# A change to a kernel

A Trainium2 kernel in raw Bass. Each change is traced through the code before it is run; then its result is given, and at the end why.

## The inputs

From the reference program:

~~~python
D_MODEL = 1024
BATCH = 1
SEQ = 256
DEPTH = 1
N_MEM = 256
HEAD_DIM = 64
N_GMLP_GROUPS = 6
N_FOX_HEADS = 6
N_MEM_HEADS = 4
D_GMLP = N_GMLP_GROUPS * HEAD_DIM
D_FOX = N_FOX_HEADS * HEAD_DIM
D_MEMQ = N_MEM_HEADS * HEAD_DIM
D_MIX = D_GMLP + D_FOX + D_MEMQ
D_IN = 2 * D_GMLP + 3 * D_FOX + N_FOX_HEADS + D_MEMQ
CHUNK = 128
Q_BLOCK = 128
D_FF = 4 * D_MODEL
RMS_EPS = 1e-6
NEG_INF = -1e30
DEPTH_2 = 2
N_MIXERS = 2
A_HEADS = 16
A_KV_HEADS = 2
A_HEAD_DIM = 64
WINDOW = 128
BLOCK = 128
NUM_BUCKETS = 32
MAX_DISTANCE = 128
B_HEADS = 16
Q_LORA = 256
KV_LORA = 128
QK_NOPE = 64
QK_ROPE = 32
V_DIM = 64
ROPE_BASE = 10000.0
D_FF_2 = 2816
EPS = 1e-6
NEG = -1e30
N_A_LAYERS = (DEPTH_2 + 1) // 2
N_B_LAYERS = DEPTH_2 // 2
A_IN_COLS = (A_HEADS + 2 * A_KV_HEADS) * A_HEAD_DIM
B_IN_COLS = Q_LORA + KV_LORA + QK_ROPE
_drawn_inputs = setup_inputs
def setup_inputs(seed=0):
    out = dict(first_inputs(seed))
    for name, value in second_inputs(seed + 1).items():
        if name != "x":
            out[name + "_2"] = value
    return out
def setup_inputs(seed=0):
    import zlib
    import numpy as np
    out = dict(_drawn_inputs(seed))
    spreads = {}
    factors = {'norm_mem': 8.0,
     'gmlp_v_norm': 3.056,
     'ffn_norm1_2': 3.314,
     'mix_norm_2': 3.024,
     'ffn_norm2_2': 3.421,
     'a_q_gain_2': 8.0,
     'a_k_gain_2': 8.0,
     'a_sinks_2': 4.31,
     'b_q_norm_2': 8.0,
     'b_kv_norm_2': 5.047,
     'b_q_gain_2': 8.0,
     'b_k_gain_2': 8.0}
    for name, (base, spread) in spreads.items():
        noise = np.random.default_rng([zlib.crc32(name.encode()), seed]).standard_normal(out[name].shape)
        drawn = base * np.exp(spread * noise) if base else spread * noise
        out[name] = __import__('jax').numpy.asarray(drawn.astype(out[name].dtype))
    for name, factor in factors.items():
        out[name] = (out[name] * factor).astype(out[name].dtype)
    return out
~~~

## The kernel

This version passes the check below. Parts that the changes do not touch are left out, as marked.

~~~python
import math
from contextlib import ExitStack
import concourse.bass as bass
from concourse import mybir
F32 = mybir.dt.float32
F32R = mybir.dt.float32r
I32 = mybir.dt.int32
ALU = mybir.AluOpType
ACT = mybir.ActivationFunctionType
AX = mybir.AxisListType
P = 128
TT = 2
TOK = TT * P
# ... lines 14 to 22 left out
def build(nc, i, out):
# ... lines 24 to 83 left out
    with ExitStack() as ctx:
# ... lines 85 to 105 left out
        ident = sb("ident", [P, P])
        tri = sb("tri", [P, 3 * P])
# ... lines 108 to 113 left out
        ps = ctx.enter_context(nc.psum_tensor("ps", [P, 8, 512], F32))
# ... lines 115 to 138 left out
        x_ready = sem("x_ready")
# ... lines 140 to 163 left out
        def load(b, source=None, turn=0):
            if b >= RAW:
                nc.sync.wait_ge(lo_ready, b - RAW + 1 + RAW * turn)
            source = blocks[b] if source is None else source
            nc.sync.dma_start(view(raw, b % RAW, shape(b)), source).then_inc(landed[b % RAW], 16)
# ... lines 169 to 177 left out
                nc.scalar.wait_ge(block_used, max(b - RING + 1, min(b - 1, 2)) + RAW * turn)
            nc.scalar.wait_ge(landed[b % RAW], 16 * (b // RAW + 1) + 16 * turn)
            n = size(b)
            nc.scalar.copy(w_hi[:, place(b), 0:n], raw[:, b % RAW, 0:n]).then_inc(hi_ready, 1)
        def split_block(b, turn=0):
            if b >= NB:
                return
            nc.vector.wait_ge(hi_ready, b + 1 + RAW * turn)
            n = size(b)
            nc.vector.tensor_tensor(w_lo[:, place(b), 0:n], raw[:, b % RAW, 0:n],
                                    w_hi[:, place(b), 0:n].bitcast(F32), ALU.subtract).then_inc(lo_ready, 1)
        QUARTERS = 4
        def split_quarter(b, quarter):
            if quarter == 0:
                nc.vector.wait_ge(hi_ready, b + 1)
            n = size(b) // QUARTERS
            cols = slice(quarter * n, (quarter + 1) * n)
            last = nc.vector.tensor_tensor(w_lo[:, place(b), cols], raw[:, b % RAW, cols],
# ... lines 196 to 201 stand in the diff
            return nc.tensor.matmul(to, still[1], moving[0], start=False, stop=stop, skip_group_check=True)
        def tokens(k):
            return h_hi[:, k, :], h_lo[:, k, :]
        def features_out(b, to, turn=0, wait_h=None, of=tokens):
            nc.tensor.wait_ge(lo_ready, b + 1 + RAW * turn)
            hi, lo = parts(b)
            k_n, cols = shape(b)
            for f in range(cols // P):
                for k in range(k_n):
                    if wait_h is not None and f == 0 and k % 2 == 0:
                        nc.tensor.wait_ge(h_lo_ready, wait_h + k // 2 + 1)
                    last = product(to(f), (hi[:, k, f * P:(f + 1) * P], lo[:, k, f * P:(f + 1) * P]),
                                   of(k), k == 0, k == k_n - 1)
            last.then_inc(block_used, 1)
        def wide_features_out(b, bank, turn=0, wait_h=None):
            nc.tensor.wait_ge(lo_ready, b + 1 + RAW * turn)
            hi, lo = parts(b)
            for f in range(2):
                for k in range(KD):
                    if wait_h is not None and f == 0 and k % 2 == 0:
                        nc.tensor.wait_ge(h_lo_ready, wait_h + k // 2 + 1)
                    nc.tensor.matmul(ps[:, bank + f, :], hi[:, k, f * P:(f + 1) * P], h_both[:, k, :, :].rearrange("p a b -> p (a b)"),
                                     start=k == 0, stop=False, skip_group_check=True)
                    last = nc.tensor.matmul(ps[:, bank + f, 0:TOK], lo[:, k, f * P:(f + 1) * P], h_both[:, k, 0, :],
                                            start=False, stop=k == KD - 1, skip_group_check=True)
            last.then_inc(block_used, 1)
        def sum_halves(to, bank):
            return nc.vector.tensor_reduce(to.rearrange("p (f t) -> p f t", f=2),
                                           ps[:, bank:bank + 2, :].rearrange("p f (h t) -> p f t h", h=2), AX.X, ALU.add)
        def tokens_out(b, to, turn=0, wait_h=None, h0=0, wait_k=None, half_done=None, before=None, half_count=1, of=tokens):
# ... lines 232 to 235 left out
            for t in order:
                if before and t == order[1]:
                    before()
                for c in range(0, cols, 512):
                    w = min(512, cols - c)
                    for k in range(k_n):
# ... lines 242 to 245 left out
                        last = product(to(t, c, w), [part[:, t * P:(t + 1) * P] for part in of(h0 + k)],
# ... lines 247 to 250 left out
        def tokens_half(b, half, bank, wait_h=None):
# ... lines 252 to 254 left out
            for t in range(TT):
                for k in range(k_n):
# ... lines 257 to 259 left out
                    last = product(ps[:, bank + t, 0:cols], [part[:, t * P:(t + 1) * P] for part in tokens(h)], (hi[:, k, :], lo[:, k, :]),
                                   h == 0, h == KD - 1)
            last.then_inc(block_used, 1)
        def y_bank(r, t):
            return (6, 0)[t] if STAGES[r][0] == "M" else 4 + 2 * t
        def turn_bank(n):
            return 2 if n in (2, 5, 8) else 0
# ... lines 267 to 272 left out
        def tile_squares(n, t, source):
            junk_free()
            squares["h"] += 1
            nc.scalar.activation(junk, source[:, t, :], ACT.Square,
                                 accum_out=sums[:, 2 * n + t:2 * n + t + 1]).then_inc(sumsq_ready, 1)
        def norm_scalar_sums(n, source, ready):
            for t in range(TT):
                ready(nc.scalar, t)
                tile_squares(n, t, source)
        def rsqrt_pool(to, sums_of, count, done, eps=EPS, negate=False):
            n = sums_of.shape[1]
            pool_then(nc.gpsimd.tensor_scalar(to, sums_of, 1.0 / count, eps, ALU.mult, ALU.add))
            last = nc.gpsimd.tensor_tensor(to, to, halves[:, 0:n], ALU.pow)
            if negate:
                pool_then(last)
                last = nc.gpsimd.tensor_scalar(to, to, -1.0, None, ALU.mult)
# ... lines 289 to 298 left out
                rsqrt_pool(rstd[:, c:c + 1], sums[:, c:c + 1], D, y_rstd)
        def norm_vector_diag(n):
            for t in range(TT):
                c = 2 * n + t
                nc.vector.wait_ge(norm_rstd, c + 1)
                if t == 0:
                    if n:
                        nc.vector.wait_ge(h_psum, 4 * n)
                    else:
                        nc.vector.wait_ge(tables_ready, 1)
                nc.vector.tensor_scalar(diag[:, t, :], ident[:, :], rstd[:, c:c + 1], None, ALU.mult).then_inc(diag_ready, 1)
        def norm_tensor_turn(n, source):
            for t in range(TT):
                nc.tensor.wait_ge(diag_ready, 2 * n + t + 1)
                for k in range(KD):
                    col = (k % 2) * TOK + t * P
                    last = nc.tensor.matmul(ps[:, k // 2, col:col + P], source[:, t, k * P:(k + 1) * P], diag[:, t, :],
                                            start=True, stop=True, skip_group_check=True)
                    if t == TT - 1 and k % 2:
# ... lines 318 to 332 stand in the diff
        row_diag_ready = sem("row_diag_ready")
        row_psum = sem("row_psum")
        row_ready = sem("row_ready")
        row = sb("row", [P, TOK])
        y_scale = sb("y_scale", [P, TT])
        row_of_both = row[:, :].unsqueeze(1).to_broadcast([P, 2, TOK])
        def row_vector_diag(n):
            for t in range(TT):
                nc.vector.wait_ge(norm_rstd, 2 * n + t + 1)
                nc.vector.tensor_scalar(y_scale[:, t:t + 1], token_scale(n, t), 0.5, None, ALU.mult)
                last = nc.vector.tensor_scalar(diag[:, t, :], ident[:, :], token_scale(n, t), None, ALU.mult)
            last.then_inc(row_diag_ready, 1)
        def row_tensor(n):
            nc.tensor.wait_ge(row_diag_ready, FEED[n] + 1)
            for t in range(TT):
                last = nc.tensor.matmul(ps[:, 4, t * P:(t + 1) * P], tri[:, 2 * P:3 * P], diag[:, t, :], start=True, stop=True, skip_group_check=True)
            last.then_inc(row_psum, 1)
        def row_vector_copy(n):
            nc.vector.wait_ge(row_psum, FEED[n] + 1)
            nc.vector.tensor_copy(row[:, :], ps[:, 4, 0:TOK]).then_inc(row_ready, 1)
            nc.vector.wait_ge(row_ready, FEED[n] + 1)
        def times_row(to, source):
            return nc.vector.tensor_tensor(to.rearrange("p (f t) -> p f t", f=2), source.rearrange("p (f t) -> p f t", f=2),
# ... lines 356 to 363 left out
        def norm_scalar_round(n):
            for j in range(4):
                nc.scalar.wait_ge(h_psum, 4 * n + j + 1)
                for half in range(2):
                    k = 2 * j + half
                    last = nc.scalar.activation(norm_home(n, k)[0], ps[:, turn_bank(n) + j, half * TOK:(half + 1) * TOK], ACT.Copy, scale=norm_gain(n, k))
                last.then_inc(h_hi_ready, 1)
        def norm_vector_split(n):
            for j in range(4):
                nc.vector.wait_ge(h_hi_ready, 4 * n + j + 1)
                for half in range(2):
                    k = 2 * j + half
                    home_hi, home_lo = norm_home(n, k)
                    last = nc.vector.scalar_tensor_tensor(home_lo, ps[:, turn_bank(n) + j, half * TOK:(half + 1) * TOK], norm_gain(n, k),
                                                          home_hi.bitcast(F32), ALU.mult, ALU.subtract)
                last.then_inc(h_lo_ready, 1)
        def y_block(r):
            return [first["out"] + 3, first["F0"] + 2 * I0 - 1,
                    first.get("F1", 0) + 3 * I1 - 1, first.get("a_out", 0) + 3, first.get("F2", 0) + 3 * I1 - 1,
                    first.get("F3", 0) + 3 * I1 - 1, first.get("b_out", 0) + 3, first.get("F4", 0) + 3 * I1 - 1][r]
# ... lines 384 to 388 left out
        def add_scaled(r, scale):
            for t in range(TT):
                for half in range(2):
# ... lines 392 to 396 left out
                    nc.vector.scalar_tensor_tensor(x[:, t, cols], ps[:, y_bank(r, t) + half, :], y_scale[:, t:t + 1] if scale is None else scale,
                                                   x[:, t, cols], ALU.mult, ALU.add).then_inc(x_ready, 1)
        def add_normed_scalar(r, m):
            for t in range(TT):
# ... lines 401 to 403 left out
                nc.scalar.activation(junk, ps[:, y_bank(r, t):y_bank(r, t) + 2, :].rearrange("p b c -> p (b c)"), ACT.Square,
                                     accum_out=sums[:, 32 + 2 * m + t:33 + 2 * m + t]).then_inc(y_sumsq, 1)
        def add_normed_vector(r, m):
            nc.vector.wait_ge(post_gain_landed, 16 * (m + 1))
            for t in range(TT):
                nc.vector.wait_ge(y_sumsq, 2 * m + t + 1)
                dve_then(nc.vector.tensor_tensor(xn[:, t, :], ps[:, y_bank(r, t):y_bank(r, t) + 2, :].rearrange("p b c -> p (b c)"),
# ... lines 411 to 413 left out
                for half in range(2):
                    cols = slice(512 * half, 512 * half + 512)
                    nc.vector.scalar_tensor_tensor(x[:, t, cols], xn[:, t, cols], rstd[:, c:c + 1], x[:, t, cols],
                                                   ALU.mult, ALU.add).then_inc(x_ready, 1)
# ... lines 418 to 438 left out
        o_psum = sem("o_psum")
        o_hi_ready = sem("o_hi_ready")
        o_lo_ready = sem("o_lo_ready")
        class Head:
# ... lines 443 to 450 left out
            def weights(self, t):
                at = t * P if self.causal else t * TOK
                return self.prob[:, at:at + self.keys(t)]
        def scores_tensor(pair):
            e = pair[0].e
            if e >= 2:
                nc.tensor.wait_ge(negmax_ready, e)
            for h in pair:
                if h.wait_tensor:
                    h.wait_tensor()
            for t in range(TT):
                n = pair[0].keys(t)
                for h in pair:
                    last = nc.tensor.matmul(ps[:, h.e % 2, t * TOK:t * TOK + n], h.q(t), h.k(n), start=True, stop=True, skip_group_check=True)
                    if t == TT - 1:
                        last.then_inc(scores_psum, 1)
        def turn_tensor(pair):
            e = pair[0].e
            if e >= 2:
                nc.tensor.wait_ge(turned_ready, e)
            for h in pair:
                nc.tensor.wait_ge(prob_ready, h.e + 1)
# ... lines 473 to 479 stand in the diff
            n = e // 2
            nc.tensor.wait_ge(turned_ready, e + 2)
            if n >= 2:
                nc.tensor.wait_ge(o_lo_ready, n - 1)
            for s in range(TT):
                q0 = s * P if pair[0].causal else 0
                for h in pair:
                    last = nc.tensor.matmul(ps[h.row:h.row + HD, 4 + n % 2, q0:TOK], h.v(s), prob_t[:, h.e % 2, s * TOK:(s + 1) * TOK - q0],
                                            start=s == 0, stop=s == TT - 1, skip_group_check=True)
                    if s == TT - 1:
# ... lines 490 to 498 stand in the diff
                    between(n)
                if 2 <= n < len(pairs) + 2:
                    turn_tensor(pairs[n - 2])
                if n >= 3:
                    values_tensor(pairs[n - 3])
                if after:
                    after(n)
        def out_rows(r, b, tile, t, begin, end):
            nc.tensor.wait_ge(lo_ready, b + 1)
            hi, lo = parts(b)
            still = h_hi[:, tile, t * P:(t + 1) * P], h_lo[:, tile, t * P:(t + 1) * P]
            for half in range(2):
                cols = slice(half * 512, (half + 1) * 512)
                last = product(ps[:, y_bank(r, t) + half, :], still, (hi[:, tile % 2, cols], lo[:, tile % 2, cols]), begin, end)
                if end and (t, half) in ((0, 1), (1, 0)):
                    last.then_inc(y_tile, 1)
            return last
        def exp_scalar(h):
            e = h.e
            nc.scalar.wait_ge(negmax_ready, e + 1)
            for t in range(TT):
                last = nc.scalar.activation(h.weights(t), h.weights(t), ACT.Exp, scale=-1.0, bias=nmx[:, e % 4, t:t + 1],
# ... lines 521 to 534 left out
        def attention_scalar(heads, between=None):
            pairs = pairs_of(heads)
            for n in range(len(pairs) + 3):
                if between:
                    between(n)
# ... lines 540 to 547 left out
        def max_vector(h):
# ... lines 549 to 554 left out
            for t in range(TT):
                n = h.keys(t)
                last = nc.vector.tensor_tensor_reduce(h.weights(t), ps[:, e % 2, t * TOK:t * TOK + n],
# ... lines 558 to 560 left out
        def prob_vector(pair):
# ... lines 562 to 567 left out
            for h in pair:
                for t in range(TT):
                    last = nc.vector.tensor_scalar(h.weights(t), h.weights(t), rden[:, h.e % 4, t:t + 1], None, ALU.mult)
# ... lines 571 to 576 left out
        def attention_vector(heads, between=None):
            pairs = pairs_of(heads)
            for n in range(len(pairs) + 4):
                if between:
                    between(n)
# ... lines 582 to 596 left out
        ws = carve(5388, G, P)
        oa = carve(5388, TT, 384)
# ... lines 599 to 634 left out
        PROJ = [(km, first["kv"], 4, True), (vm, first["kv"] + 1, 5, False), (uv[:, :, 384:768], I_V, 6, False),
# ... lines 636 to 649 left out
        heads_m1 = [head_mem(h) for h in range(HM)] + [head_fox(h) for h in range(H1)]
        NBK, AH = 32, 16
# ... lines 652 to 692 left out
        def bias_tensor(c):
# ... lines 694 to 696 left out
            for half in range(2):
                to, marks = ps[:, 2 * (c % 2) + half, :], hot[c % 2][:, half * 512:(half + 1) * 512]
                nc.tensor.matmul(to, table_hi, marks, start=True, stop=False, skip_group_check=True)
                last = nc.tensor.matmul(to, table_lo, marks, start=False, stop=True, skip_group_check=True)
# ... lines 701 to 744 left out
        E_A = len(heads_m1)
        A_TURN_BANK = [0, 1, 2, 6, 7]
# ... lines 747 to 759 left out
        heads_a = [head_a(h) for h in range(AH)]
        BH, QK = 16, 96
        qb = carve(0, TT, BH * QK)
        kvb = carve(3072, TT, BH * P)
        qk_t = arena[0:QK, 7168:8192].rearrange("p (b c) -> p b c", b=2)
# ... lines 765 to 767 left out
        cn = arena[:, 9932:10700].rearrange("p (t c) -> p t c", t=TT)
        kc = scratch[:, :].rearrange("p (t h d) -> p t h d", t=TT, h=BH)
# ... lines 770 to 778 left out
        qb_col, kb_col = keep[0:QK, 512:513], keep[0:QK, 513:514]
# ... lines 780 to 808 left out
        kc_ready = sem("kc_ready")
        qk_psum = sem("qk_psum")
        qk_out = sem("qk_out")
        E_B = E_A + AH
        def head_b(h):
            def wait_tensor():
                nc.tensor.wait_ge(qk_out, h + 1)
            return Head(E_B + h, lambda t: qk_t[:, h % 2, t * P:(t + 1) * P], lambda n: qk_t[:, h % 2, TOK:TOK + n],
                        lambda s: kvb[:, s, h * P + HD:(h + 1) * P], lambda t: causal[:, 2 * P - t * P:3 * P],
                        lambda t: minus_rs_q[:, q_at(t, h):q_at(t, h) + 1], h // 2, (h % 2) * HD, prob_causal,
                        wait_tensor=wait_tensor, wait_vector={0: lambda: nc.vector.wait_ge(qk_rstd, 3), EARLY: lambda: nc.vector.wait_ge(qk_rstd, 4)}.get(h))
        heads_b = [head_b(h) for h in range(BH)]
        def turn_qk_tensor(h):
            if h >= BH:
                return
            if h >= 2:
                nc.tensor.wait_ge(qk_out, h - 1)
            if h == EARLY_KEYS:
                nc.tensor.wait_ge(kc_ready, 2 * TT)
# ... lines 828 to 835 stand in the diff
                return
            nc.scalar.wait_ge(qk_psum, h + 1)
            if h >= 2:
                nc.scalar.wait_ge(scores_psum, E_B + h - 1)
            nc.scalar.activation(qk_t[:, h % 2, 0:TOK], ps[0:QK, 6 + h % 2, 0:TOK], ACT.Copy, scale=qb_col)
            nc.scalar.activation(qk_t[:, h % 2, TOK:2 * TOK], ps[0:QK, 6 + h % 2, TOK:2 * TOK], ACT.Copy, scale=kb_col).then_inc(qk_out, 1)
        def rope_queries(engine, then, tiles, h0, h1, buffers, done):
            for t in tiles:
                q = qb[:, t, :].rearrange("p (h d) -> p h d", h=BH)
                q1, q2 = q[:, h0:h1, HD:HD + 16], q[:, h0:h1, HD + 16:QK]
                a, b = buffers
                def turn(name):
                    return rot[name][:, t, :].unsqueeze(1).to_broadcast([P, h1 - h0, 16])
                engine.tensor_tensor(a, q1, turn("q1s"), ALU.mult)
                engine.tensor_tensor(b, q2, turn("q2s"), ALU.mult)
                engine.tensor_tensor(q1, q1, turn("q1c"), ALU.mult)
                then(engine.tensor_tensor(q2, q2, turn("q2c"), ALU.mult))
                engine.tensor_tensor(q1, q1, b, ALU.subtract)
# ... lines 854 to 866 left out
        def hidden_bank(bank):
            return lambda f: ps[:, bank, f * TOK:(f + 1) * TOK]
# ... lines 869 to 1011 left out
        def _(pool):
            pool_then(nc.gpsimd.memset(ident[:, :], 1.0))
            pool_then(nc.gpsimd.affine_select(out=ident[:, :], in_=ident[:, :], compare_op=ALU.is_equal, fill=0.0,
                                              base=0, pattern=[[-1, P]], channel_multiplier=1))
            pool_then(nc.gpsimd.memset(tri[:, 0:P], 0.0))
            pool_then(nc.gpsimd.memset(tri[:, P:3 * P], 1.0))
            pool_then(nc.gpsimd.affine_select(out=tri[:, P:2 * P], in_=tri[:, P:2 * P], compare_op=ALU.is_ge, fill=0.0,
# ... lines 1019 to 1033 left out
            nc.gpsimd.affine_select(out=ws, in_=ws, compare_op=ALU.is_ge, fill=0.0,
# ... lines 1035 to 1057 left out
            if "MA" in STAGES:
                pool.wait_ge(x_ready, 4)
# ... lines 1060 to 1082 left out
            if "MB" in STAGES:
# ... lines 1084 to 1087 left out
                pool.wait_ge(x_ready, 16)
# ... lines 1089 to 1095 left out
                for t in range(TT):
                    pool.wait_ge(k_sums, t + 1)
                    rsqrt_pool(rs_k[:, t * BH:(t + 1) * BH], ss_k[:, t * BH:(t + 1) * BH], QK, qk_rstd)
# ... lines 1099 to 1106 left out
                rsqrt_pool(minus_rs_q[:, early], ss_q[:, early], 1, qk_rstd, eps=QK * EPS, negate=True)
                pool.wait_ge(q_sums, 2)
                late = slice(TT * EARLY, TT * BH)
                rsqrt_pool(minus_rs_q[:, late], ss_q[:, late], 1, qk_rstd, eps=QK * EPS, negate=True)
# ... lines 1111 to 1116 left out
        def _(sp):
# ... lines 1118 to 1120 left out
            for source in gain_sources:
                n = source.shape[0] * KD
                sp.dma_start(gain_rows[row:row + n, :], source.rearrange("a (k p) -> (a k) p", p=P)).then_inc(gain_landed, 16)
# ... lines 1124 to 1141 left out
            sp.dma_start(gq, i["b_q_gain_2"][0:1, :].to_broadcast([P, QK])).then_inc(pos_landed, 16)
            sp.dma_start(gk, i["b_k_gain_2"][0:1, :].to_broadcast([P, QK])).then_inc(pos_landed, 16)
            load(3)
            sp.dma_start(ws, i["gmlp_w_s"][0].rearrange("g t s -> t g s")).then_inc(small_landed, 16)
# ... lines 1146 to 1152 left out
            if "F0" in STAGES:
                relu_steps(sp, relu_load)
                load(b_down(I0 - 1))
                sp.wait_ge(x_ready, 4)
# ... lines 1157 to 1174 left out
            for t in range(TT):
                sp.wait_ge(x_ready, x_halves(len(STAGES) - 1, t, 1))
# ... lines 1177 to 1179 left out
        def _(scalar):
# ... lines 1181 to 1188 left out
            def project_out(p):
                to, b, bank, _ = PROJ[p]
                halves_of = p in PROJ_HALVES
                scalar.wait_ge(block_used, b + (2 if halves_of else 1))
                n = to.shape[2]
                source = ps[:, bank:bank + 2, 0:n] if halves_of else ps[:, bank, :].rearrange("p (a b) -> p a b", a=2)[:, :, 0:n]
                nc.scalar.copy(to, source).then_inc(proj_out, 1)
# ... lines 1196 to 1249 left out
            attention_scalar(heads_m1, gated_round)
# ... lines 1251 to 1253 left out
            def norm_scalar(n, r, late):
                scalar.wait_ge(x_ready, x_halves(r, 0, 1))
                tile_squares(n, 0, x)
                norm_scalar_round(n)
                scalar.wait_ge(x_ready, x_halves(r, 1, 1))
# ... lines 1259 to 1272 left out
            if "MA" in STAGES:
                norm_scalar(4, 2, late_block("F1"))
                def turned_a(p):
# ... lines 1276 to 1279 left out
                    to = qt_a[:, 2 * p - 2:2 * p, :] if p else kt_a[:, :, :]
                    nc.scalar.activation(to, ps[:, A_TURN_BANK[p], :].rearrange("p (k t) -> p k t", k=2), ACT.Copy,
# ... lines 1282 to 1289 left out
                for p in range(5):
                    b = first["a_in"] + p
                    scalar.wait_ge(block_used, b + 1)
                    to = qa[:, :, 256 * p - 256:256 * p] if p else kva
                    if p == 0:
                        scalar.wait_ge(norm_rstd, 10)
                    for t in range(TT):
                        last = nc.scalar.activation(to[:, t, :], ps[:, 4 + p % 4, 256 * t:256 * t + 256], ACT.Copy, scale=token_scale(4, t))
# ... lines 1298 to 1314 left out
                attention_scalar(heads_a, late_turned)
# ... lines 1316 to 1320 left out
            if "MB" in STAGES:
# ... lines 1322 to 1324 left out
                for p, (kinds, c0, w) in enumerate(((((2, 256, 384), (4, 384, 416)), 256, 160), (((0, 0, 256),), 0, 256))):
                    b = first["b_in"] + p
                    scalar.wait_ge(block_used, b + 1)
                    bank = ps[:, 4 + p, :].rearrange("p (t c) -> p t c", t=TT)
                    if p == 0:
                        scalar.wait_ge(norm_rstd, 16)
                    for t in range(TT):
                        last = nc.scalar.activation(cb[:, t, c0:c0 + w], bank[:, t, 0:w], ACT.Copy, scale=token_scale(7, t))
                    last.then_inc(c_out, 1)
                    for at, begin, end in kinds:
                        for t in range(TT):
# ... lines 1336 to 1338 left out
                            nc.scalar.activation(junk[:, begin:end], bank[:, t, begin - c0:end - c0], ACT.Square, scale=token_scale(7, t),
# ... lines 1340 to 1348 left out
                bank = ps[:, 0:4, :].rearrange("p b c -> p (b c)")
                nc.scalar.copy(kvb[:, 0, :], bank).then_inc(up_scalar, 1)
                nc.scalar.activation(kc[:, 0, :, 0:HD], heads_of(bank), ACT.Square).then_inc(k_squares, 1)
# ... lines 1352 to 1355 left out
                nc.scalar.activation(kc[:, 1, :, 0:HD], heads_of(kvb[:, 1, :]), ACT.Square).then_inc(k_squares, 1)
                for t in range(TT):
# ... lines 1358 to 1361 left out
                    bank = ps[:, 2 + 2 * t:4 + 2 * t, :].rearrange("p b c -> p (b c)")
                    nc.scalar.copy(qb[:, t, 0:1024], bank).then_inc(up_scalar, 1)
                    nc.scalar.activation(q_sq[t][:, 0:1024], bank, ACT.Square).then_inc(q_squares, 1)
                scalar.wait_ge(block_used, up + 3)
                nc.scalar.copy(qb[:, :, 1024:1536], ps[:, 0:2, :]).then_inc(up_scalar, 1)
# ... lines 1367 to 1375 left out
                def next_pair(n):
# ... lines 1377 to 1380 left out
                attention_scalar(heads_b, next_pair)
# ... lines 1382 to 1386 left out
        def _(vector):
# ... lines 1388 to 1410 left out
            def gelu_begin(n):
                vector.wait_ge(proj_out, 3 + n)
                source = gelu_of(n)
                dve_then(nc.vector.tensor_tensor(g1[n], source, source, ALU.mult))
                dve_then(nc.vector.tensor_scalar(g1[n], g1[n], 0.044715, 1.0, ALU.mult, ALU.add))
                nc.vector.tensor_tensor(g1[n], g1[n], source, ALU.mult).then_inc(gelu_in, 1)
            def gelu_end(n):
                vector.wait_ge(gelu_tanh, n + 1)
                source = gelu_of(n)
                dve_then(nc.vector.scalar_tensor_tensor(source, g1[n], 1.0, source, ALU.add, ALU.mult))
                dve_then(nc.vector.tensor_scalar(source, source, 0.5, None, ALU.mult))
# ... lines 1422 to 1482 left out
            def gated_split(n):
                if n == 1:
                    vector.wait_ge(mixed_psum, 1)
                    for t in range(TT):
                        for g in range(G):
                            c = slice(g * HD, (g + 1) * HD)
                            last = nc.vector.scalar_tensor_tensor(oa[:, t, c], ps[:, 6 + t, c], bs_t[:, g:g + 1], uv[:, t, c], ALU.add, ALU.mult)
                    last.then_inc(oa_ready, 1)
                if n == 3:
                    for a, (h, bank) in enumerate(((slice(0, 2), ps[:, 6, :]), (slice(2, 3), ps[:, 7, 0:256]))):
                        vector.wait_ge(oa_hi, a + 1)
                        nc.vector.tensor_tensor(h_lo[:, h, :], bank.rearrange("p (k t) -> p k t", t=TOK), h_hi[:, h, :].bitcast(F32),
# ... lines 1495 to 1499 left out
            attention_vector(heads_m1, gated_split)
# ... lines 1501 to 1522 left out
            if "MA" in STAGES:
# ... lines 1524 to 1560 left out
                attention_vector(heads_a, between_a)
# ... lines 1562 to 1566 left out
            if "MB" in STAGES:
                norm_vector(7, late_block("F3"))
                vector.wait_ge(b_small, 64)
                def latent(n, at, cols):
                    vector.wait_ge(c_rstd, n)
                    vector.wait_ge(c_out, n)
                    for t in range(TT):
                        last = nc.vector.scalar_tensor_tensor(cn[:, t, cols], cb[:, t, cols], rs_c[:, at + t:at + t + 1],
                                                              c_gain[:, cols], ALU.mult, ALU.mult)
                    last.then_inc(cn_ready, 1)
                def split_latent(n, h, bank):
                    vector.wait_ge(c_hi, n)
                    nc.vector.tensor_tensor(h_lo[:, h, :], bank.rearrange("p (k t) -> p k t", t=TOK), h_hi[:, h, :].bitcast(F32),
# ... lines 1580 to 1594 left out
                def key_sums(t):
                    vector.wait_ge(k_squares, t + 1)
                    of = ss_k[:, t * BH:(t + 1) * BH]
                    dve_then(nc.vector.tensor_reduce(of, kc[:, t, :, 0:HD], AX.X, ALU.add))
                    nc.vector.tensor_scalar(of, of, ss_c[:, 4 + t:5 + t], None, ALU.add).then_inc(k_sums, 1)
                def whole_keys(t, h0, h1):
# ... lines 1601 to 1606 left out
                    nc.vector.tensor_tensor(kc[:, t, h0:h1, 0:HD], kvb[:, t, :].rearrange("p (h c) -> p h c", h=BH)[:, h0:h1, 0:HD],
                                            rs.to_broadcast([P, h1 - h0, HD]), ALU.mult)
                    nc.vector.tensor_tensor(kc[:, t, h0:h1, HD:QK], cb[:, t, 384:416].unsqueeze(1).to_broadcast([P, h1 - h0, 32]),
                                            rs.to_broadcast([P, h1 - h0, 32]), ALU.mult).then_inc(kc_ready, 1)
                def query_sums(t, h0, h1):
                    return nc.vector.tensor_reduce(ss_q[:, q_at(t, h0):q_at(t, h0) + h1 - h0],
                                                   q_sq[t][:, h0 * QK:h1 * QK].rearrange("p (h d) -> p h d", d=QK), AX.X, ALU.add)
# ... lines 1614 to 1627 left out
                query_sums(1, 0, EARLY).then_inc(q_sums, 1)
                vector.wait_ge(q_squares, 4)
                for t in range(TT):
                    last = query_sums(t, EARLY, BH)
                last.then_inc(q_sums, 1)
                def between_vector(n):
                    if n < TT:
                        whole_keys(n, EARLY_KEYS, BH)
                    if 2 <= n < 8:
                        for q in (2 * n - 4, 2 * n - 3):
                            split_quarter(up + 3 + q // QUARTERS, q % QUARTERS)
                    if n == 10:
                        split_block(first["b_out"] + 3)
                attention_vector(heads_b, between_vector)
                split_block(first["b_out"] + 4)
                add_scaled(6, 1.0)
            if "F4" in STAGES:
                ffn_vector("F4", 8, 7, first["b_out"] + 6)
# ... lines 1646 to 1654 stand in the diff
                    tensor.wait_ge(proj_out, PROJ_FREE[p])
                if p in PROJ_HALVES:
                    for half in halves_now:
                        tokens_half(b + half, half, bank, wait_h=4 if p == 2 and half == 0 else None)
                elif features:
                    features_out(b, lambda f: ps[:, bank, f * TOK:(f + 1) * TOK], wait_h=0 if p == 0 else None, of=memory_tokens if p == 0 else tokens)
                else:
                    tokens_out(b, lambda t, c, w: ps[:, bank, t * TOK + c:t * TOK + c + w], of=memory_tokens)
            project(0)
            tensor.wait_ge(h_hi_ready, 4)
            tensor.wait_ge(h_lo_ready, 4)
            norm_tensor_turn(1, x)
            project(1)
            project(2)
            tensor.wait_ge(table_ready, 1)
            bias_tensor(0)
            project(3)
            bias_tensor(1)
            project(4, (0,))
            bias_tensor(2)
            project(4, (1,))
            bias_tensor(3)
            project(5)
            bias_tensor(4)
            project(6)
            bias_tensor(5)
            project(7)
            bias_tensor(6)
            tensor.wait_ge(lf_ready, 1)
            nc.tensor.matmul(ps[0:6, 7, 0:TOK], lf[:, 0, :], tri[:, P:3 * P], start=True, stop=False, skip_group_check=True)
            nc.tensor.matmul(ps[0:6, 7, 0:TOK], lf[:, 1, :], tri[:, 0:2 * P], start=False, stop=True, skip_group_check=True).then_inc(ct_psum, 1)
            project(8)
# ... lines 1687 to 1693 stand in the diff
            tensor.wait_ge(proj_out, 9)
            def gated_turn(n):
                if n == 0:
                    tensor.wait_ge(v_ready, 1)
                    tensor.wait_ge(ws_t_ready, 3)
                    tensor.wait_ge(nct_ready, 1)
                    for t in range(TT):
                        for g in range(G):
                            last = nc.tensor.matmul(ps[:, 6 + t, g * HD:(g + 1) * HD], ws_t[:, g, :], uv[:, t, 384 + g * HD:384 + (g + 1) * HD],
                                                    start=True, stop=True, skip_group_check=True)
                    last.then_inc(mixed_psum, 1)
                    tensor.wait_ge(bias_out, CHUNKS)
                if n == 2:
# ... lines 1707 to 1714 stand in the diff
                return out_rows(0, first["out"] + place // 2, tile, t, place == 0, place == KD - 1)
            def early_rows_m1(n):
                if n == 4:
                    tensor.wait_ge(oa_lo, 2)
                    out_m1(0, 0)
                    out_m1(1, 0)
                if n == 5:
                    tensor.wait_ge(negmax_ready, E_A)
                    out_m1(0, 1)
                    out_m1(1, 1).then_inc(block_used, 1)
                if n == 6:
# ... lines 1726 to 1732 stand in the diff
                out_m1(2, t)
            tensor.wait_ge(o_lo_ready, 3)
            for t in range(TT):
                last = out_m1(3, t)
            last.then_inc(block_used, 1)
            tensor.wait_ge(o_lo_ready, 4)
            for t in range(TT):
                out_m1(4, t)
            tensor.wait_ge(o_lo_ready, 5)
            for t in range(TT):
                last = out_m1(5, t)
            last.then_inc(block_used, 1)
            def out_pair(stage, pair, t):
                r, pairs_ahead = {"a_out": (3, 5), "b_out": (6, 13)}[stage]
                nc.tensor.wait_ge(o_lo_ready, pairs_ahead + pair + 1)
                last = out_rows(r, first[stage] + pair // 2, pair, t, pair == 0, pair == KD - 1)
                if pair % 2 and t == TT - 1:
                    last.then_inc(block_used, 1)
# ... lines 1751 to 1753 left out
                        out_pair(stage, pair, t)
            if "F0" in STAGES:
                plain_tensor_turn(2)
                relu_steps(tensor, relu_tensor)
                second_product("F0", b_down(I0 - 1), I0 - 1, (I0 - 1) % 3, False, True)
            def ffn_tensor(st, n):
                plain_tensor_turn(n)
                swiglu_steps(tensor, st, lambda st, s, turn=0: swiglu_tensor(st, n, s, turn))
                second_product(st, b_lower(st, I1 - 1), I1 - 1, (I1 - 1) % 2, False, True)
            if "F1" in STAGES:
                ffn_tensor("F1", 3)
            if "MA" in STAGES:
                plain_tensor_turn(4)
                def turn_a(p):
                    tensor.wait_ge(a_scaled, p + 1)
                    if p >= 3:
                        tensor.wait_ge(a_squares, p)
                    for k in range(2):
# ... lines 1772 to 1778 stand in the diff
                        tensor.wait_ge(a_squares, p - 3)
                    tokens_out(first["a_in"] + p, lambda t, c, w: ps[:, 4 + p % 4, t * TOK + c:t * TOK + c + w],
                               wait_h=16 if p == 0 else None, before=(lambda: scores_tensor(heads_a[0:2])) if p == 4 else None)
                    if p >= 2:
                        turn_a(p - 2)
                def late_turns(n):
                    if n == 1:
                        turn_a(3)
                        tensor.wait_ge(a_turned_out, 3)
                    if n == 4:
                        turn_a(4)
                def early_rows_a(n):
                    if n == 5:
                        tensor.wait_ge(a_turned_out, 5)
                        out_pair("a_out", 0, 0)
                    if n == 6:
                        out_pair("a_out", 1, 0)
                    if n == 7:
                        out_pair("a_out", 2, 0)
                    if n == 8:
                        tensor.wait_ge(negmax_ready, E_B)
                        out_pair("a_out", 0, 1)
                        out_pair("a_out", 1, 1)
                    if n == 9:
                        out_pair("a_out", 2, 1)
                        out_pair("a_out", 3, 0)
# ... lines 1805 to 1811 stand in the diff
                ffn_tensor("F3", 6)
            if "MB" in STAGES:
                plain_tensor_turn(7)
                for p in range(2):
                    tokens_out(first["b_in"] + p, lambda t, c, w: ps[:, 4 + p, t * TOK + c:t * TOK + c + w],
                               wait_h=28 if p == 0 else None)
                def turn_latent(n, chunks, bank):
                    tensor.wait_ge(cn_ready, n)
# ... lines 1820 to 1827 stand in the diff
                tokens_out(up, lambda t, c, w: ps[:, 4 * t + c // 512, 0:w], h0=2, half_done=up_half,
                           before=lambda: tensor.wait_ge(c_squares, 6))
                tensor.wait_ge(k_squares, 1)
                turn_latent(2, [0, 1], 0)
# ... lines 1832 to 1837 stand in the diff
                tensor.wait_ge(q_roped, 1)
                turn_qk_tensor(0)
                turn_qk_tensor(1)
                def next_pair(n):
                    turn_qk_tensor(2 * n + 2)
                    turn_qk_tensor(2 * n + 3)
                def early_rows_b(n):
                    if n == 7:
                        out_pair("b_out", 0, 0)
                        out_pair("b_out", 1, 0)
                    if n == 8:
                        tensor.wait_ge(negmax_ready, E_B + BH)
                        out_pair("b_out", 0, 1)
                        out_pair("b_out", 1, 1)
                    if n == 9:
                        out_pair("b_out", 2, 0)
                        out_pair("b_out", 2, 1)
                        out_pair("b_out", 3, 0)
# ... lines 1856 to 1862 stand in the diff
def kernel(**inputs):
    import numpy as np
    import concourse.bacc as bacc
    from concourse.bass_utils import run_bass_kernel_spmd
    nc = bacc.Bacc("TRN2", target_bir_lowering=False, num_devices=1)
    arrays, args = {}, {}
    for name, value in inputs.items():
        a = np.ascontiguousarray(value)
        arrays[f"in_{name}"] = a
        args[name] = nc.dram_tensor(f"in_{name}", a.shape, mybir.dt.from_np(a.dtype), kind="ExternalInput").ap()
    first_of = [-3.0e38] + [float(k if k <= 16 else math.ceil(16 * 8 ** ((k - 16) / 16))) for k in range(1, 32)]
    pairs = np.array([[a, b] for a, b in zip(first_of, first_of[1:] + [3.0e38])], np.float32)
    constants = {"bucket_edges": np.concatenate([pairs] * 4),
                 "rope_freq": (np.float32(10000.0) ** (-np.arange(0, 32, 2, dtype=np.float32) / np.float32(32)))[None, :]}
    for name, a in constants.items():
        arrays[f"const_{name}"] = a
        args[name] = nc.dram_tensor(f"const_{name}", a.shape, F32, kind="ExternalInput").ap()
    out = nc.dram_tensor("out", (TOK, D), F32, kind="ExternalOutput").ap()
# ... lines 1881 to 1883 left out
~~~

## The check

Each version is built for the chip and then run in the instruction-level simulator with its race detector on. The run must end, and the outputs must be finite and agree with the reference within bounds. A version can fail by a data race, a semaphore race, a deadlock, NaN or inf, wrong values, a read of memory that it has not written, or a refusal by the build. The simulator fills memory that was never written with NaN and refuses most reads of bytes that still belong to an earlier tile. The race detector takes semaphore waits and drains, with what follows from them, as order. Queue order serves between TensorE's matmuls and transposes, except in the row-tile case below; on another engine it does not order a compute instruction's write after an earlier compute instruction's read, whatever the distance. It also counts as data races, when nothing orders them, two engines on one PSUM bank and 32-partition quadrant, reads included; two matmuls from different row tiles of one tiling mode into one bank and quadrant; and two Pool instructions in which different Q7 cores both read or both write the same 16 partitions, the cores being counted from each operand's start partition. A wait on an engine's compute instruction covers its earlier compute instructions. Most reads of SBUF or PSUM bytes last written under another tensor's name are refused, padding included.

## Change 1, to the kernel above

~~~diff
--- before.py
+++ after.py
@@ -196,6 +196,11 @@
                                            w_hi[:, place(b), cols].bitcast(F32), ALU.subtract)
             if quarter == QUARTERS - 1:
                 last.then_inc(lo_ready, 1)
+        def turned(to, source):
+            return nc.tensor.matmul(to, source, ident[:, :], start=True, stop=True, skip_group_check=True)
+        def keep_busy(bank, count):
+            for _ in range(count):
+                nc.tensor.matmul(ps[:, bank, 0:TOK], ident[:, :], tri[:, 0:TOK], start=True, stop=True, skip_group_check=True)
         def product(to, still, moving, start, stop):
             nc.tensor.matmul(to, still[0], moving[0], start=start, stop=False, skip_group_check=True)
             nc.tensor.matmul(to, still[0], moving[1], start=False, stop=False, skip_group_check=True)
@@ -318,15 +323,23 @@
                         last.then_inc(h_psum, 1)
         def x_halves(r, t, half):
             return 4 * r + 2 * t + half + 1
+        TURN_IDLE = {2: (5, 2, 2), 3: (2, 3, 2)}
         def plain_tensor_turn(n):
-            for t in range(TT):
+            ahead, amid, behind = TURN_IDLE.get(n, (0, 0, 3))
+            left = y_bank(n - 2, 0) + 1
+            keep_busy(turn_bank(n) + 3, ahead)
+            for t in range(TT):
+                if t:
+                    nc.tensor.wait_ge(x_ready, x_halves(n - 2, 0, 1))
+                    keep_busy(left, amid)
                 for half in range(2):
                     nc.tensor.wait_ge(x_ready, x_halves(n - 2, t, half))
                     for k in range(4 * half, 4 * half + 4):
                         col = (k % 2) * TOK + t * P
-                        last = nc.tensor.transpose(ps[:, turn_bank(n) + k // 2, col:col + P], x[:, t, k * P:(k + 1) * P], ident[:, :])
+                        last = turned(ps[:, turn_bank(n) + k // 2, col:col + P], x[:, t, k * P:(k + 1) * P])
                         if t == TT - 1 and k % 2:
                             last.then_inc(h_psum, 1)
+            keep_busy(left, behind)
         def token_scale(n, t):
             return rstd[:, 2 * n + t:2 * n + t + 1]
         FEED = {2: 0, 3: 1, 5: 2, 6: 3, 8: 4}
@@ -473,7 +486,7 @@
                 for s in range(TT):
                     for t in range(s if h.causal else 0, TT):
                         col = s * TOK + t * P - (s * P if h.causal else 0)
-                        last = nc.tensor.transpose(ps[:, 2 + h.e % 2, col:col + P], h.weights(t)[:, s * P:(s + 1) * P], ident[:, :])
+                        last = turned(ps[:, 2 + h.e % 2, col:col + P], h.weights(t)[:, s * P:(s + 1) * P])
                 last.then_inc(turned_psum, 1)
         def values_tensor(pair):
             e = pair[0].e
@@ -490,9 +503,10 @@
                         last.then_inc(o_psum, 1)
         def pairs_of(heads):
             return [heads[n:n + 2] for n in range(0, len(heads), 2)]
-        def attention_tensor(heads, between=None, after=None, begun=0):
+        def attention_tensor(heads, between=None, after=None, begun=0, idle={}, idle_bank=5):
             pairs = pairs_of(heads)
             for n in range(len(pairs) + 3):
+                keep_busy(idle_bank, idle.get(n, 0))
                 if begun <= n < len(pairs):
                     scores_tensor(pairs[n])
                 if between:
@@ -828,8 +842,8 @@
             if h == EARLY:
                 nc.tensor.wait_ge(q_roped_late, 1)
             for t in range(TT):
-                nc.tensor.transpose(ps[0:QK, 6 + h % 2, t * P:(t + 1) * P], qb[:, t, h * QK:(h + 1) * QK], ident[:, :])
-                last = nc.tensor.transpose(ps[0:QK, 6 + h % 2, TOK + t * P:TOK + (t + 1) * P], kc[:, t, h, :], ident[:, :])
+                turned(ps[0:QK, 6 + h % 2, t * P:(t + 1) * P], qb[:, t, h * QK:(h + 1) * QK])
+                last = turned(ps[0:QK, 6 + h % 2, TOK + t * P:TOK + (t + 1) * P], kc[:, t, h, :])
             last.then_inc(qk_psum, 1)
         def turned_qk_scalar(h):
             if h >= BH:
@@ -1646,9 +1660,11 @@
         @block.tensor
         def _(tensor):
             tensor.wait_ge(tables_ready, 1)
+            keep_busy(6, 4)
             tensor.wait_ge(gain_landed, 16 * len(gain_sources))
             nc.tensor.transpose(ps[:, 7, 0:GAIN_ROWS], gain_rows[:, :], ident[0:GAIN_ROWS, 0:GAIN_ROWS]).then_inc(gain_psum, 1)
             norm_tensor_turn(0, mem)
+            keep_busy(6, 5)
             def project(p, halves_now=(0, 1)):
                 _, b, bank, features = PROJ[p]
                 if p in PROJ_FREE and halves_now[0] == 0:
@@ -1687,7 +1703,7 @@
             tensor.wait_ge(ws_ready, 1)
             tensor.wait_ge(proj_out, 8)
             for g in range(G):
-                nc.tensor.transpose(ps[:, 5 + g // 4, g % 4 * P:(g % 4 + 1) * P], ws[:, g, :], ident[:, :])
+                turned(ps[:, 5 + g // 4, g % 4 * P:(g % 4 + 1) * P], ws[:, g, :])
             nc.tensor.transpose(ps[:, 6, 256:262], bs, ident[0:6, 0:6]).then_inc(ws_psum, 1)
             bias_tensor(7)
             tensor.wait_ge(bias_out, CHUNKS - 1)
@@ -1707,8 +1723,8 @@
                     tensor.wait_ge(oa_ready, 1)
                     for k in range(3):
                         for t in range(TT):
-                            last = nc.tensor.transpose(ps[:, 6 + k // 2, k % 2 * TOK + t * P:k % 2 * TOK + (t + 1) * P],
-                                                       oa[:, t, k * P:(k + 1) * P], ident[:, :])
+                            last = turned(ps[:, 6 + k // 2, k % 2 * TOK + t * P:k % 2 * TOK + (t + 1) * P],
+                                                       oa[:, t, k * P:(k + 1) * P])
                     last.then_inc(oa_psum, 1)
             def out_m1(tile, t):
                 place = M1_TILES.index(tile)
@@ -1726,7 +1742,7 @@
                     tensor.wait_ge(o_lo_ready, 2)
                     out_m1(6, 0)
                     out_m1(7, 0)
-            attention_tensor(heads_m1, gated_turn, early_rows_m1)
+            attention_tensor(heads_m1, gated_turn, early_rows_m1, idle={2: 4, 3: 2, 4: 2})
             out_m1(6, 1)
             out_m1(7, 1).then_inc(block_used, 1)
             for t in range(TT):
@@ -1772,7 +1788,7 @@
                         for t in range(TT):
                             c = k * P
                             source = qa[:, t, 256 * (p - 1) + c:256 * (p - 1) + c + P] if p else kd[:, t, c:c + P]
-                            last = nc.tensor.transpose(ps[:, A_TURN_BANK[p], k * TOK + t * P:k * TOK + (t + 1) * P], source, ident[:, :])
+                            last = turned(ps[:, A_TURN_BANK[p], k * TOK + t * P:k * TOK + (t + 1) * P], source)
                     last.then_inc(a_turned, 1)
                 for p in range(5):
                     if p >= 4:
@@ -1805,7 +1821,7 @@
                         out_pair("a_out", 3, 1)
                         out_pair("a_out", 4, 0)
                         out_pair("a_out", 4, 1)
-                attention_tensor(heads_a, late_turns, early_rows_a, begun=1)
+                attention_tensor(heads_a, late_turns, early_rows_a, begun=1, idle={2: 1, 3: 3})
                 late_rows("a_out")
             if "F2" in STAGES:
                 ffn_tensor("F2", 5)
@@ -1820,8 +1836,9 @@
                     for k in chunks:
                         for t in range(TT):
                             col = (k - chunks[0]) * TOK + t * P
-                            last = nc.tensor.transpose(ps[:, bank, col:col + P], cn[:, t, k * P:(k + 1) * P], ident[:, :])
+                            last = turned(ps[:, bank, col:col + P], cn[:, t, k * P:(k + 1) * P])
                     last.then_inc(c_turned, 1)
+                    keep_busy(*((6, 6), (1, 3))[n - 1])
                     tensor.wait_ge(c_lo, n)
                 up = first["b_up"]
                 turn_latent(1, [2], 7)
@@ -1832,6 +1849,7 @@
                 tokens_out(up + 1, lambda t, c, w: ps[:, 2 + 2 * t + c // 512, 0:w], half_done=up_half,
                            before=lambda: tensor.wait_ge(up_vector, 1))
                 tokens_out(up + 2, lambda t, c, w: ps[:, t, 0:w])
+                keep_busy(7, 6)
                 tensor.wait_ge(q_squares, 4)
                 tensor.wait_ge(kc_ready, 2)
                 tensor.wait_ge(q_roped_first, 1)
@@ -1856,7 +1874,7 @@
                         out_pair("b_out", 3, 1)
                         out_pair("b_out", 4, 0)
                         out_pair("b_out", 4, 1)
-                attention_tensor(heads_b, next_pair, early_rows_b)
+                attention_tensor(heads_b, next_pair, early_rows_b, idle={0: 6, 1: 2, 2: 3, 3: 3}, idle_bank=4)
                 late_rows("b_out")
             if "F4" in STAGES:
                 ffn_tensor("F4", 8)
~~~

### Trace

1. Hunks in order.
   - New `turned(to, source)`: plain F32 matmul against `ident`. New `keep_busy(bank, count)`: matmuls of `ident` by `tri[:, 0:TOK]` into columns 0:256 of a bank.
   - `plain_tensor_turn`: idle matmuls in `turn_bank(n)+3` and `left`, one more `x_ready` wait, transposes to `turned`.
   - `turn_tensor`: `turned` into banks 2 and 3.
   - `attention_tensor`: idle matmuls per trip.
   - `turn_qk_tensor`: `turned` into banks 6 and 7, 96 rows.
   - Start: bank 6, 4 and then 5 idle.
   - ws (banks 5, 6), oa (6, 7), M1 idle {2:4, 3:2, 4:2} in bank 5, `turn_a`, MA idle {2:1, 3:3} in bank 5.
   - `turn_latent`: idle (6,6) and (1,3). After `up + 2`: (7,6). MB idle {0:6, 1:2, 2:3, 3:3} in bank 4.

2. Is `turned` the same value as the transpose? Out = source.T @ ident. Each output is one product by 1.0 plus 127 products by 0, in F32. The kernel already multiplies x-type sources by the F32 `diag` in `norm_tensor_turn`, so that operand pairing is in use. Both operands sit in SBUF and the output in PSUM, within one bank (at most 128 columns). The two transposes that need a smaller identity (gain_rows, `bs`) stay as they were. Values match provided fp32 matmul keeps the source's digits.

3. A matmul differs from a transpose where a source partition holds NaN or inf, since 0*NaN spreads along the row. Sources: x, cn, qa/kd, oa, qb, kc, ws and the probabilities. For a causal head with t=0, `keys(0)`=128, and s=1 starts at t=1, so no columns beyond the keys are read. kc columns 0:64 and 64:96 are both written by `whole_keys` before `kc_ready`. Nothing printed leaves a hole.

4. `start=True` clears bits across the whole bank and written quadrants. Does any call hit a bank with an open accumulation? Open groups live in y banks (M: 6,7 and 0,1; F: 4..7), in values banks 4/5, in projections and hidden products, in `bias_tensor` (banks 0..3) and in the two `lf` matmuls (bank 7). The values group for a pair opens and closes inside one `values_tensor`. Projections, hidden products and the bias and `lf` groups likewise end before an idle call. Each site is tested below.

5. Start: `tensor.wait_ge(tables_ready, 1)` precedes `keep_busy(6, 4)`. Is `tri` written by then? The ident instructions and both tri memsets end in `pool_then`, and none of them carries `tables_ready`; the increment stands at or after tri's affine_select, on a line left out. Bank 6 has had no reader. The gain transpose uses bank 7 and the turn uses banks 0..3. The second call precedes `project(2)`, the first user of bank 6.

6. `plain_tensor_turn(2)`: ahead 5 in bank 5, before any `x_ready` wait. Bank 5 was last written by values pair 3 (4 + 3%2). The tensor queue has passed `tensor.wait_ge(o_lo_ready, 5)`, and the count of 4 already covers pair 3's evacuation. Its y banks are 6,7,0,1, so bank 5 carries no y. For t=1: `x_halves(0,0,1)` = 2, so both halves of tile 0 (banks 6 and 7) have been read by the add; then two matmuls go to `left` = 7. Behind: x_ready >= 4 has passed, bank 7 again. The turn itself uses banks 2..5, so its unread results are untouched.

7. n=3: y banks are 4,5 / 6,7 and the turn uses 0..3. Ahead: bank 3, 2 times, after the last `second_product` of F0. Could a reader of turn 2's output still be on bank 3? That product consumes the split hidden values, which exist only after turn 2's PSUM reads; its wait lines are left out. The vector split comes last, so its completion covers the rest. Amid: x_ready >= 6, so `left`=5 of tile 0 is read. Behind: x_ready >= 8.

8. Other n, (0,0,3): n=4,6,7 give left 5; n=5,8 give left 7 with turn banks 2..5. All follow the last x_ready wait of r=n-2, whose adds read those banks. For normed adds, the scalar Square precedes through `y_sumsq`. The row matmul and its vector copy use bank 4, never 5 or 7. The added wait asks for a count that the next wait in that t exceeds anyway, so it cannot deadlock.

9. M1 attention, bank 5 at n=2,3,4. Earlier users: projections, closed by `tensor.wait_ge(proj_out, 9)`, and ws transposes g=0..3, closed by `tensor.wait_ge(ws_t_ready, 3)` at n=0. Values pair 0 takes bank 4 at n=3. Pair 1 takes bank 5 at n=4, after that trip's `keep_busy`. No read of bank 5 is pending in trips 2 to 4.

10. MA, bank 5 at n=2,3. `tokens_out` p=1 put data there. The scalar copy is behind `a_scaled` 2 (turn_a(1)), and the squares behind `a_squares` 3, waited in turn_a(3) at n=1. So both precede trip 2. A_TURN_BANK holds 0,1,2,6,7, without 5. Pair 1's values follow at n=4.

11. MB latent 1: bank 7 holds the latent, idle goes to bank 6. F3's y in bank 6 was read before x_ready 24, waited in turn 7. b_in sits in banks 4 and 5. Latent 2: latent in bank 0 (two chunks, 512 columns), idle in bank 1 after `tensor.wait_ge(k_squares, 1)`, which follows the scalar's copy and Square of banks 0:4.

12. `keep_busy(7, 6)` after `up + 2` comes before `q_squares` 4. Bank 7 held the key projection's tile 1 (banks 4..7). The only wait so far is `up_vector` 1. The scalar squares tile 1 from `kvb[:, 1, :]` in SBUF, so the PSUM reader is the vector copy. If that copy were cut in two with separate counts, bank 7 might still be read. The copy's line is left out; a single count over all four banks fits the printed wait. Latent 1's reads of bank 7 closed at `c_lo` 1. The queries use banks 2..5 and 0,1, so nothing else reads 7.

13. MB attention, bank 4 at n=0..3. Query tile 1 (banks 4,5) was read by the scalar before `q_squares` 4. Turn_qk uses 6,7, scores 0,1, turns 2,3. Values pair 0 opens bank 4 at n=3 after the idle matmuls. That differs from the default bank 5 but is equally free.

14. Row tiles: all added matmuls contract over 128 partitions, so they do not form new row-tile pairs. Idle matmuls increment no semaphore, so no count changes; every `last.then_inc` still sits on a real product.

15. Forecast: no fault follows from the printed lines. The riskiest access is the idle write to bank 7 in MB, closed by `up_vector` 1 if that counts the whole copy; next is bank 3 ahead of turn 3, closed by the hidden split's wait. A pass is expected, a PSUM data race being the alternative.

Verdict before the run: it passes the check (chance of passing: 84 in 100).

### Result

The version passed the check.

## Why change 1 passed

A near version failed with a data race:

~~~text
PsumBankConflict: PSUM bank conflict (core 0): Activation READ(ps) and the earlier PE WRITE(ps) both use PSUM bank 5, partitions 0-31, and nothing orders them: the earlier instruction is PE instruction #3195 and engine Activation is only synchronized with PE instructions through #3194.
Prior Instruction I-6834 :  PE Matmult out=[dt.float32@ps_set+2560:[[4096, 128], [1, 256]]] in=[dt.float32@tri_set:[[384, 128], [1, 256]], dt.float32@ident_set:[[128, 128], [1, 128]]] start_tensor_calc=True stop_tensor_calc=True tile_size=(128, 128) tile_position=(0, 0) 
[cut]
~~~

From that version to this one:

~~~diff
--- before.py
+++ after.py
@@ -504,8 +504,8 @@
         def pairs_of(heads):
             return [heads[n:n + 2] for n in range(0, len(heads), 2)]
-        def attention_tensor(heads, between=None, after=None, begun=0, idle={}):
+        def attention_tensor(heads, between=None, after=None, begun=0, idle={}, idle_bank=5):
             pairs = pairs_of(heads)
             for n in range(len(pairs) + 3):
-                keep_busy(5, idle.get(n, 0))
+                keep_busy(idle_bank, idle.get(n, 0))
                 if begun <= n < len(pairs):
                     scores_tensor(pairs[n])
@@ -1822,5 +1822,5 @@
                         out_pair("a_out", 4, 0)
                         out_pair("a_out", 4, 1)
-                attention_tensor(heads_a, late_turns, early_rows_a, begun=1, idle={2: 1, 3: 3, 4: 1})
+                attention_tensor(heads_a, late_turns, early_rows_a, begun=1, idle={2: 1, 3: 3})
                 late_rows("a_out")
             if "F2" in STAGES:
@@ -1875,5 +1875,5 @@
                         out_pair("b_out", 4, 0)
                         out_pair("b_out", 4, 1)
-                attention_tensor(heads_b, next_pair, early_rows_b, idle={0: 6, 1: 2, 2: 3, 3: 3})
+                attention_tensor(heads_b, next_pair, early_rows_b, idle={0: 6, 1: 2, 2: 3, 3: 3}, idle_bank=4)
                 late_rows("b_out")
             if "F4" in STAGES:
~~~

The tightest place is the idle matmuls inside `attention_tensor`, because values banks follow the global head number. `values_tensor` takes `n = e // 2` and writes bank `4 + n % 2`. `E_A = len(heads_m1)` is 4 + 6 = 10 (heads from `N_MEM_HEADS` and `N_FOX_HEADS`), so the first MA pair has n = 5 and its output goes to bank 5 on trip 3.

In this version `idle={2: 1, 3: 3}` ends on trip 3, and `keep_busy` runs at the top of that trip, before `values_tensor(pairs[0])`. Later bank-5 reads wait for the values, which cover the earlier idle writes on PE.

The near version had `4: 1` as well. On trip 4 its idle matmul follows the first pair's values directly, since `early_rows_a` does nothing at n = 3. The message fits: PE #3195 is `tri` by `ident` into offset 2560, bank 5, and Activation is synchronized only through #3194, likely the last values matmul carrying `o_psum`. The read is likely the rounding of that output. The deciding rule is the checker's: two engines on one PSUM bank and quadrant need an order. The Trainium skill's PSUM page says the same. Dropping `4: 1` removes the pair.

On a chip. No chip run of this version is shown, and a pass in the simulator leaves that open.

The trace in hindsight. Step 10 reached the right verdict through a wrong bank. Its "Pair 1's values follow at n=4" is false: that pair has e = 12, n = 6, bank 4; bank 5 is taken by pair 0 (e = 10, n = 5) on trip 3, after that trip's idle matmuls. Step 13's "Values pair 0 opens bank 4 at n=3" is false too: `E_B` = 26 gives n = 13, bank 5; bank 4 is pair 1's, on trip 4, still after the last idle trip. Step 9 is right, as M1 starts at e = 0.

Steps 5, 7 and 12 rested on left-out lines (`tables_ready`, the hidden split, the copy behind `up_vector`); the pass settles those doubts for the checker only.

To carry over. When filler matmuls are added to a software-pipelined attention loop, compute the output bank from the global head index of each call, and check each filler trip against the trip on which that bank's values are written and still unread.
